# A change to a kernel

A Trainium2 kernel in Tile. Each change is traced through the code before it is run; then its result is given, and at the end why.

## The inputs

From the reference program:

~~~python
D_MODEL = 1024
BATCH = 1
SEQ = 2048
DEPTH = 1
D_INNER = D_MODEL
M_WIDTH = D_INNER // 2
M_HEADS = 4
M_HEAD_DIM = M_WIDTH // M_HEADS
H_WIDTH = D_INNER - M_WIDTH
H_GROUPS = 8
HYENA_ORDER = 2
N_DIR = 2
CHUNK = 128
FILTER_EMB = 33
FILTER_HIDDEN = 64
N_SIN = 3
DECAY_TARGET = 1e-2
FAST_DECAY_PCT = 0.3
SLOW_DECAY_PCT = 1.5
D_FF = 4 * D_MODEL
N_GATE = 2 * N_DIR * M_HEADS
EPS = 1e-6
OFF_MQ = 0
OFF_MK = OFF_MQ + M_WIDTH
OFF_HV = OFF_MK + M_WIDTH
OFF_HX1 = OFF_HV + H_WIDTH
OFF_HX2 = OFF_HX1 + H_WIDTH
N_CONV = OFF_HX2 + H_WIDTH
OFF_MV = N_CONV
OFF_MO = OFF_MV + M_WIDTH
OFF_GATE = OFF_MO + M_WIDTH
N_IN = OFF_GATE + N_GATE
kernel_name = "hybrid_mlstm_hyena_sandwich_block"
_drawn_inputs = setup_inputs
def setup_inputs(seed: int = 0) -> dict:
    key = jax.random.key(seed)
    ks = jax.random.split(key, 32)
    f32 = jnp.float32
    nrm = lambda k, shape, scale: jax.random.normal(k, shape, f32) * scale
    gain = lambda k, n: 1.0 + 0.05 * jax.random.normal(k, (n,), f32)
    i_bias = nrm(ks[6], (M_HEADS,), 0.1)
    f_bias = jnp.linspace(3.0, 6.0, M_HEADS, dtype=f32) + nrm(ks[7], (M_HEADS,), 0.1)
    i_bias_b = nrm(ks[8], (M_HEADS,), 0.1)
    f_bias_b = jnp.linspace(3.0, 6.0, M_HEADS, dtype=f32) + nrm(ks[9], (M_HEADS,), 0.1)
    return {
        "x": jax.random.normal(ks[0], (BATCH, SEQ, D_MODEL), f32),
        "norm_mix_pre": gain(ks[1], D_MODEL),
        "norm_mix_post": gain(ks[2], D_MODEL),
        "norm_mlp_pre": gain(ks[3], D_MODEL),
        "norm_mlp_post": gain(ks[4], D_MODEL),
        "w_in": nrm(ks[5], (D_MODEL, N_IN), D_MODEL ** -0.5),
        "b_gates": jnp.concatenate([i_bias, f_bias, i_bias_b, f_bias_b]),
        "conv_w": nrm(ks[10], (3, N_CONV), 3 ** -0.5),
        "conv_b": nrm(ks[11], (N_CONV,), 0.02),
        "mlstm_norm_w": gain(ks[12], M_WIDTH),
        "hyena_norm_w": gain(ks[13], H_WIDTH),
        "filt_w1": nrm(ks[14], (FILTER_EMB, FILTER_HIDDEN), FILTER_EMB ** -0.5),
        "filt_b1": nrm(ks[15], (FILTER_HIDDEN,), 0.02),
        "filt_w2": nrm(ks[16], (FILTER_HIDDEN, FILTER_HIDDEN), FILTER_HIDDEN ** -0.5),
        "filt_b2": nrm(ks[17], (FILTER_HIDDEN,), 0.02),
        "filt_w3": nrm(ks[18], (FILTER_HIDDEN, FILTER_HIDDEN), FILTER_HIDDEN ** -0.5),
        "filt_b3": nrm(ks[19], (FILTER_HIDDEN,), 0.02),
        "filt_w4": nrm(ks[20], (FILTER_HIDDEN, N_DIR * HYENA_ORDER * H_WIDTH), FILTER_HIDDEN ** -0.5),
        "filt_freq": 1.0 + 0.05 * jax.random.normal(ks[21], (N_SIN, FILTER_HIDDEN), f32),
        "filt_bias": nrm(ks[22], (HYENA_ORDER, H_WIDTH), 0.1),
        "w_out": nrm(ks[23], (D_INNER, D_MODEL), D_INNER ** -0.5),
        "w_mlp_in": nrm(ks[24], (D_MODEL, D_FF), D_MODEL ** -0.5),
        "w_mlp_out": nrm(ks[25], (D_FF, D_MODEL), D_FF ** -0.5),
    }
def setup_inputs(seed=0):
    import zlib
    import numpy as np
    out = dict(_drawn_inputs(seed))
    spreads = {}
    factors = {'filt_bias': 3.608}
    for name, (base, spread) in spreads.items():
        noise = np.random.default_rng([zlib.crc32(name.encode()), seed]).standard_normal(out[name].shape)
        drawn = base * np.exp(spread * noise) if base else spread * noise
        out[name] = __import__('jax').numpy.asarray(drawn.astype(out[name].dtype))
    for name, factor in factors.items():
        out[name] = (out[name] * factor).astype(out[name].dtype)
    return out
~~~

## The kernel

This version passes the check below. Parts that the changes do not touch are left out, as marked.

~~~python
import math
from contextlib import ExitStack
import numpy as np
import concourse.bass as bass
from concourse import mybir
F32 = mybir.dt.float32
F32R = mybir.dt.float32r
AF = mybir.ActivationFunctionType
ALU = mybir.AluOpType
AX = mybir.AxisListType
PSUM = bass.MemoryType.PSUM
DRAM = bass.MemoryType.DRAM
S = 2048
D = 1024
DFF = 4096
# ... lines 16 to 26 stand in the diff
    u = np.ascontiguousarray(x, dtype=np.float32).view(np.uint32).astype(np.uint64)
    u = (u + 0x7FF + ((u >> 12) & 1)) & 0xFFFFF000
    return u.astype(np.uint32).view(np.float32)
def _parts(x):
# ... lines 31 to 34 left out
def host_constants():
    f32 = np.float32
    tp = 2.0 * np.pi
    out = {}
    def half_dft(na):
        a = np.arange(na)[:, None]
        j = np.arange(32)[None]
        re = np.cos(tp * ((a * j) % 64) / 64)
        im = -np.sin(tp * ((a * j) % 64) / 64)
# ... lines 44 to 46 left out
    s1 = np.zeros((128, 2, 128))
    s1i = np.zeros((128, 2, 128))
# ... lines 49 to 52 left out
    for b in range(4):
        q = slice(b * 32, b * 32 + 32)
        s1[q, 0, q] = re
        s1[q, 1, q] = im
        s1i[q, 0, q] = wre.T / 4096
        s1i[q, 1, q] = wim.T / 4096
# ... lines 59 to 117 left out
    hi, lo = math.log(1e-2) / 0.3, math.log(1e-2) / 1.5
# ... lines 119 to 122 left out
    pa, pb = p % 64, p // 64
    out["c_t"] = np.ascontiguousarray(-np.stack([tn[64 * pa + 2 * g + pb] for g in range(32)], axis=1))
    return out
class Builder:
    def __init__(self, nc, tc, io, out):
        self.nc, self.tc, self.io, self.out = nc, tc, io, out
        self.pe, self.dve, self.act, self.pool = nc.tensor, nc.vector, nc.scalar, nc.gpsimd
    def mm3(self, ps, w, x, first, last):
        pe = self.pe
        if not isinstance(x, tuple):
            pe.matmul(ps, w, x, start=first, stop=last)
            return
        pe.matmul(ps, w[1], x[0], start=first, stop=False)
        pe.matmul(ps, w[0], x[1], start=False, stop=False)
        pe.matmul(ps, w[0], x[0], start=False, stop=last)
    def split(self, hi, lo, src, eng_lo=None, eng_hi=None):
        eng_hi = eng_hi or self.act
        if eng_hi is self.act:
            self.act.copy(hi, src)
        else:
            eng_hi.tensor_copy(hi, src)
        (eng_lo or self.dve).tensor_tensor(lo, src, hi.bitcast(F32), ALU.subtract)
    def operand(self, wk, src, name, bufs, eng_lo=None, eng_hi=None):
        if name not in SPLIT:
            return src
        hi = wk.tile(list(src.shape), F32R, tag="hi" + name, name="hi", bufs=bufs)
        lo = wk.tile(list(src.shape), F32R, tag="lo" + name, name="lo", bufs=bufs)
        self.split(hi, lo, src, eng_lo, eng_hi)
        return hi, lo
    def stage_const(self, wk, name, src, shape, bufs):
        parts = name in SPLIT
        t = wk.tile(shape + [256 if parts else 128], F32R if parts else F32, tag="c" + name, name="c" + name, bufs=bufs)
        if parts:
            self.pool.dma_start(t, src)
        else:
            self.load(t, src)
        return t
    @staticmethod
    def pick(name, c):
        return (c[:, 0:128], c[:, 128:256]) if name in SPLIT else c
    @staticmethod
    def skew(n, lag, early, late, cost=1.0):
        held = {}
        for i in range(n + lag):
            if i < n:
                held[i] = early(i)
            if i >= lag:
                late(i - lag, held.pop(i - lag))
            yield cost
    @staticmethod
    def weave(*parts):
        live = [[g, n, 0.0] for g, n in parts]
        while live:
            p = min(live, key=lambda q: q[2] / q[1])
            try:
                p[2] += next(p[0])
            except StopIteration:
                live.remove(p)
    def load(self, out, in_):
        self.nc.sync.dma_start(out, in_)
    def store(self, out, in_):
        self.nc.scalar.dma_start(out, in_)
    def rstd(self, pool, ss, n, w, tag):
        sd = pool.tile([128, w], F32, tag=tag + "_sd", name=tag + "_sd")
        self.act.activation(sd, ss, AF.Sqrt, scale=1.0 / n, bias=self.eps)
        r = pool.tile([128, w], F32, tag=tag + "_r", name=tag + "_r")
        self.dve.reciprocal(r, sd)
        return r
    def build(self):
        tc, nc = self.tc, self.nc
        with ExitStack() as c:
            cp = c.enter_context(tc.tile_pool(name="cp", bufs=1))
            dr = c.enter_context(tc.tile_pool(name="dr", bufs=1, space=DRAM))
# ... lines 196 to 205 left out
            self.ks = [dt([32, 64, 2, 512], f"ks{o}") for o in range(2)]
            self.kn = [dt([1, 512], f"kn{o}") for o in range(2)]
            self.vp = [dt([16, 128, 512], f"vp{i}") for i in range(3)]
            self.qk = [dt([4, 128, S], f"qk{i}") for i in range(2)]
# ... lines 210 to 217 stand in the diff
            with ExitStack() as c2:
                self.weave((self.filters(c2), 100), (self.normalise(c2), 40))
            with ExitStack() as c2:
                self.weave((self.project_hyena(c2), 260), (self.spectra(c2), 50))
            with ExitStack() as c2:
# ... lines 223 to 230 stand in the diff
        hs.close()
        yield from self.gates()
        with ExitStack() as c:
            yield from self.mlstm(c)
    def filters(self, c):
        tc, nc, io = self.tc, self.nc, self.io
        pe, dve, act, pool = self.pe, self.dve, self.act, self.pool
        if True:
            kp = c.enter_context(tc.tile_pool(name="kp", bufs=1, side="right"))
            wk = c.enter_context(tc.tile_pool(name="kwk", bufs=2, side="right"))
            ps = c.enter_context(tc.tile_pool(name="kps", bufs=6, space=PSUM))
            w1 = kp.tile([66, 128], F32, name="w1")
            w23 = kp.tile([128, 2, 128], F32, name="w23")
            pool.memset(w1, 0.0)
            pool.memset(w23, 0.0)
            bf = kp.tile([128, 6], F32, name="bf")
            for i in range(2):
                o = 64 * i
                self.load(w1[33 * i:33 * i + 33, o:o + 64], io["filt_w1"])
                self.load(w23[o:o + 64, 0, o:o + 64], io["filt_w2"])
                self.load(w23[o:o + 64, 1, o:o + 64], io["filt_w3"])
# ... lines 252 to 257 stand in the diff
                for q in range(4):
                    cs = slice(q * 512, q * 512 + 512)
                    rows = 66 if n == 0 else 128
                    if n == 0:
                        self.load(hid[0:66, cs], io["c_z"][:, cs])
                    pt = ps.tile([128, 512], F32, tag="k", name="pt")
                    pe.matmul(pt, w, hid[0:rows, cs], start=True, stop=True)
# ... lines 265 to 276 stand in the diff
            self.load(w4f[0:64], io["filt_w4"][:, 0:1024])
            self.load(w4f[64:128], io["filt_w4"][:, 1024:2048])
            w4 = self.operand(kp, w4f, "w4", 1)
            delta = kp.tile([128, 512], F32, name="delta")
            self.load(delta, io["c_delta"][0].partition_broadcast(128))
            tcol = kp.tile([128, 32], F32, name="tcol")
            self.load(tcol, io["c_t"])
            s1k = self.pick("s1k", self.stage_const(kp, "s1k", io["c_s1k"], [128], 1))
            hv = hid.rearrange("p (a b) -> p b a", b=64)
# ... lines 286 to 292 left out
            def filt(i):
                g, o = divmod(i, 2)
                lg = lt[g % NB]
                if o == 0:
                    for e in range(2):
                        rows = slice(64 * e, 64 * e + 64)
                        src = hv[rows, 2 * g:2 * g + 2, :]
                        hi = lg[0][rows, :, 32 * e:32 * e + 32]
                        dve.tensor_copy(hi, src)
                        if parts:
                            dve.tensor_tensor(lg[1][rows, :, 32 * e:32 * e + 32], src, hi.bitcast(F32), ALU.subtract)
                    ew[g] = wk.tile([128, 512], F32, tag="ew", name="ew")
                    act.activation(ew[g], delta, AF.Exp, scale=tcol[:, g:g + 1])
                lw = tuple(e.rearrange("p b a -> p (b a)") for e in lg)
                pt = ps.tile([128, 512], F32, tag="k", name="pt")
                cs = slice(512 * o, 512 * o + 512)
                if parts:
                    self.mm3(pt, lw, (w4[0][:, cs], w4[1][:, cs]), True, True)
                else:
                    self.mm3(pt, lw[0], w4[:, cs], True, True)
                kt = wk.tile([128, 512], F32, tag="kt", name="kt", bufs=3)
                dve.tensor_tensor(kt, pt, ew[g], ALU.mult)
                if g == 0:
                    fb = wk.tile([1, 512], F32, tag="ew", name="fb")
                    self.load(fb, io["filt_bias"][o:o + 1, :])
                    dve.tensor_tensor(kt[0:1], kt[0:1], fb, ALU.add)
                return self.operand(wk, kt, "s1k", 3, eng_lo=pool)
            def spread(i, x):
                g, o = divmod(i, 2)
                p2 = ps.tile([128, 512], F32, tag="k", name="p2")
                self.mm3(p2, s1k, x, True, True)
                if o == 0:
                    ew["st"] = wk.tile([128, 2, 512], F32, tag="kst", name="kst", bufs=2)
                st = ew["st"]
                act.copy(st[:, o], p2)
                if o == 1:
                    for q in range(4):
                        self.store(self.dk[:, 32 * q + g, :, :], st[32 * q:32 * q + 32])
            ew = {}
            yield from self.skew(64, 2, filt, spread, 1.4)
    def spectra(self, c):
        tc, io = self.tc, self.io
        dve, act, pool = self.dve, self.act, self.pool
        wk = c.enter_context(tc.tile_pool(name="k2", bufs=2, side="right"))
        ps = c.enter_context(tc.tile_pool(name="k2ps", bufs=2, space=PSUM))
        grp = {}
        def read(i):
            j, o = divmod(i, 2)
            if o == 0:
                grp["c"] = self.stage_const(wk, "s2k", io["c_s2k"][j], [128], 2)
                grp["rd"] = wk.tile([128, 2, 512], F32, tag="krd", name="krd")
                self.load(grp["rd"], self.dk[j])
            return grp["c"], self.operand(wk, grp["rd"][:, o, :], "s2k", 2, eng_hi=dve)
        def spectrum(i, cx):
            j, o = divmod(i, 2)
            pt = ps.tile([128, 512], F32, tag="k", name="pt")
            self.mm3(pt, self.pick("s2k", cx[0]), cx[1], True, True)
            so = wk.tile([128, 512], F32, tag="kso", name="kso")
            act.copy(so, pt)
            if j == 0:
                self.store(self.kn[o], so[64:65])
                dve.memset(so[64:65], 0.0)
# ... lines 355 to 370 stand in the diff
            ho = hi[:, 4 * half:4 * half + 4, c0:c0 + 128]
            self.act.copy(ho, pt)
            self.dve.tensor_tensor(lo[:, 4 * half:4 * half + 4, c0:c0 + 128], pt, ho.bitcast(F32), ALU.subtract)
    def normalise(self, c):
        tc, io = self.tc, self.io
        wk = c.enter_context(tc.tile_pool(name="nwk", bufs=2, side="right"))
        ps = c.enter_context(tc.tile_pool(name="nps", bufs=2, space=PSUM))
        wb = wk.tile([128, D], F32, tag="wb", name="wb", bufs=1)
        self.load(wb, io["norm_mix_pre"].partition_broadcast(128))
# ... lines 380 to 382 left out
        for t in range(16):
            xt = wk.tile([128, D], F32, tag="xt", name="xt", bufs=2)
            self.load(xt, io["x"][0, 128 * t:128 * t + 128, :])
            xn = self.norm_tile(wk, xt, wb, "pre")
            self.transpose_split(ps, xn, *self.hn[t // 4], 128 * (t % 4))
            yield 2.0
    def weights(self, wk, c0, n):
        wv = self.io["w_in"].rearrange("(k p) c -> p k c", p=128)
        out = []
        for q in range(2):
            wf = wk.tile([128, 4, n], F32, tag="wf", name="wf")
            self.load(wf, wv[:, 4 * q:4 * q + 4, c0:c0 + n])
            w = [wk.tile([128, 4, n], F32R, tag=f"w{e}", name=f"w{e}", bufs=4) for e in range(2)]
            self.split(w[0], w[1], wf)
            out.append(w)
        return lambda k: (out[k // 4][0][:, k % 4, :], out[k // 4][1][:, k % 4, :])
    def project_hyena(self, c):
        tc, nc, io = self.tc, self.nc, self.io
        pe, dve, act, pool = self.pe, self.dve, self.act, self.pool
        hn, cw = self.hn, self.cw
        wk = c.enter_context(tc.tile_pool(name="pwk", bufs=2, side="right"))
        ps = c.enter_context(tc.tile_pool(name="pps", bufs=4, space=PSUM))
        pt2 = c.enter_context(tc.tile_pool(name="ptr", bufs=2, space=PSUM))
        grp = {}
        def block(i):
            ct, b = 8 + i // 4, i % 4
            if b == 0:
                grp["w"] = self.weights(wk, 128 * ct, 128)
# ... lines 411 to 428 left out
        def turn(i, yp):
# ... lines 430 to 433 left out
            for hg in range(4):
# ... lines 435 to 437 left out
                st = wk.tile([128, 4, 128], F32, tag="vst", name="vst")
# ... lines 439 to 441 left out
    def project_rest(self, c):
        tc, nc, io = self.tc, self.nc, self.io
        pe, dve, act, pool = self.pe, self.dve, self.act, self.pool
        hn, cw = self.hn, self.cw
        ps = c.enter_context(tc.tile_pool(name="pps2", bufs=3, space=PSUM))
        wk = c.enter_context(tc.tile_pool(name="rwk", bufs=2, side="right"))
# ... lines 448 to 458 left out
        for ct in range(8):
            w = self.weights(wk, 128 * ct, 128)
            us = []
# ... lines 462 to 487 left out
        grp = {}
# ... lines 489 to 498 left out
        def turn(i, yc):
# ... lines 500 to 503 left out
            st = wk.tile([128, 4, 128], F32, tag="vst", name="vst")
            dve.tensor_copy(st, pt)
            c0 = 128 * (ct % 4)
            self.store(self.vo[ct // 4][512 * b:512 * b + 512, c0:c0 + 128].rearrange("(q p) c -> p q c", p=128), st)
        yield from self.skew(32, 1, block, turn, 5.6)
    def gates(self):
        tc, nc, io, dt = self.tc, self.nc, self.io, self.dt
# ... lines 511 to 514 left out
        with ExitStack() as c:
            gp = c.enter_context(tc.tile_pool(name="gp", bufs=1))
            ps = c.enter_context(tc.tile_pool(name="gps", bufs=1, space=PSUM))
            T = lambda name, shape=(128, 128): gp.tile(list(shape), F32, name=name)
# ... lines 519 to 523 left out
            for kind in range(2):
                g = T(f"gin{kind}")
                for d in range(2):
                    r0 = d * 8 + kind * 4
# ... lines 528 to 557 left out
            st = T("st", (128, 2))
            dve.tensor_copy(st[:, 0:1], bc[:, 127:128])
            dve.tensor_tensor(st[:, 1:2], bc[:, 127:128], cm[:, 127:128], ALU.add)
            self.store(st_d, st)
# ... lines 562 to 565 left out
            dve.tensor_tensor_scan(mr[:, 1:17], sr[:, :, 0], sr[:, :, 1], 0.0, ALU.add, ALU.max)
            ms = T("ms", (128, 2))
            for i in range(2):
                self.store(m_d[i], mr[:, i:i + 16])
                self.load(ms[:, i:i + 1], m_d[i].rearrange("a c -> (a c)").unsqueeze(1))
# ... lines 571 to 574 left out
            act.activation(quant[:, 1, :], mt, AF.Exp, scale=-1.0, bias=ms[:, 0:1])
            dve.tensor_tensor(tmp, bc, mt, ALU.add)
            act.activation(quant[:, 2, :], tmp, AF.Exp, scale=-1.0)
            dve.tensor_tensor(gm, bc[:, 127:128], ms[:, 1:2], ALU.subtract)
            act.activation(quant[:, 3, :], r, AF.Exp, bias=gm)
            dve.tensor_scalar(quant[:, 3, :], quant[:, 3, :], KSCALE, None, ALU.mult)
            act.activation(dc, gm, AF.Exp, bias=ms[:, 0:1])
            self.store(de_d, dc)
            self.load(self.decay, de_d.rearrange("a b -> (a b)").partition_broadcast(128))
# ... lines 584 to 595 left out
            mo = T("mo")
            dve.tensor_copy(mo, pt)
            self.store(self.mrow, mo)
            yield 5.0
# ... lines 600 to 618 stand in the diff
        def weighted(d, g):
            pt = ps.tile([128, 4, 128], F32, tag="kt", name="ptk")
            for i in range(4):
# ... lines 622 to 624 left out
            c0 = 64 * d + 16 * h + 4 * g
            dve.tensor_tensor(kw, pt, self.qt[:, 3, c0:c0 + 4].unsqueeze(2).to_broadcast([128, 4, 128]), ALU.mult)
# ... lines 627 to 629 left out
        for step in range(15):
# ... lines 631 to 633 left out
            for d in range(2):
                ch = step if d == 0 else 15 - step
                pv = ps.tile([128, 129], F32, tag="kv", name="pv", bufs=2)
                pe.matmul(pv, kws[d, ch // 4][:, ch % 4, :], v[:, ch, :], start=True, stop=True)
                col = 64 * d + 16 * h + step
                nxt = ch + 1 if d == 0 else ch - 1
# ... lines 640 to 648 stand in the diff
            g, i = divmod(ch, 4)
            if i == 0:
                mb = grp["mb"] = wk.tile([128, 2, 4, 128], F32, tag="mb", name="mb", bufs=2)
# ... lines 652 to 657 stand in the diff
            cs = slice(128 * ch, 128 * ch + 128)
            for d in range(2):
                col = 64 * d + 16 * h + ch
                act.activation(mb[:, d, i, :], mb[:, d, i, :], AF.Exp, scale=-1.0, bias=self.qt[:, 0, col:col + 1])
            pS = ps.tile([128, 128], F32, tag="kt", name="pS")
            pe.matmul(pS, k[:, cs], q[:, cs], start=True, stop=True)
            pm = wk.tile([128, 2, 128], F32, tag="pm", name="pm", bufs=4)
            dve.scalar_tensor_tensor(pm, pS.unsqueeze(1).to_broadcast([128, 2, 128]), KSCALE, mb[:, :, i, :],
                                     ALU.mult, ALU.mult)
            pb = ps.tile([128, 2, 129], F32, tag="kv", name="pb", bufs=2)
            bs = wk.tile([128, 2, 129], F32, tag="bs", name="bs", bufs=4)
            for d in range(2):
                col = 64 * d + 16 * h + ch
                pe.matmul(pb[:, d, :], q[:, cs], sts[d][:, ch, :], start=True, stop=True)
# ... lines 672 to 680 stand in the diff
            num = grp["num"]
            pa = ps.tile([128, 2, 129], F32, tag="ab", name="pa")
            for d in range(2):
                pe.matmul(pa[:, d, :], pm[:, d, :], v[:, ch, :], start=True, stop=True)
            dve.tensor_tensor(num[:, i], pa, bs, ALU.add)
# ... lines 686 to 690 left out
            dve.scalar_tensor_tensor(den, nd, -1.0, nd, ALU.mult, ALU.max)
            dve.tensor_tensor(den, den, ex, ALU.max)
            dve.reciprocal(den, den)
            nv = num[:, :, :, 0:128]
# ... lines 695 to 701 stand in the diff
            sq = wk.tile([128, 4, 128], F32, tag="sq", name="sq", bufs=1)
            act.activation(sq, ht[:, 4 * g:4 * g + 4, :], AF.Square)
# ... lines 704 to 710 stand in the diff
        wk, ps = pools
        d1 = [dt([32, 128, 512], f"d1{o}") for o in range(2)]
        d2 = [dt([32, 128, 512], f"d2{o}") for o in range(2)]
        s1 = self.stage_const(wk, "s1", io["c_s1"], [128, 2], 1)
        s1i = self.stage_const(wk, "s1i", io["c_s1i"], [128, 2], 1)
        def bank(name):
            return ps.tile([128, 512], F32, tag="h", name=name)
        def pair(tag, bufs=2):
            return wk.tile([128, 2, 512], F32, tag=tag, name=tag, bufs=bufs)
        def first(o, h, u):
            st = pair("st")
            for r in range(2):
                pt = bank("p1")
                self.mm3(pt, self.pick("s1", s1[:, r]), u, True, True)
                act.copy(st[:, r, :], pt)
            for b in range(4):
                r0 = 32 * b + 2 * h
                self.store(d1[o][:, r0:r0 + 2, :], st[32 * b:32 * b + 32])
        def fetch(h):
            ut = wk.tile([128, 512], F32, tag="us", name="ut")
            self.load(ut, self.vp[0][h])
            return self.operand(wk, ut, "s1", 2, eng_lo=pool)
        yield from self.skew(16, 1, fetch, lambda h, u: first(0, h, u), 1.7)
        for o in range(2):
            grp = {}
            def product(j):
                e = j % 2
                if e == 0:
                    grp["rd"] = pair("rd")
                    self.load(grp["rd"], d1[o][j:j + 2].rearrange("j p c -> p j c"))
                c2 = self.stage_const(wk, "s2", io["c_s2"][j], [128], 2)
                ci = self.stage_const(wk, "s2i", io["c_s2i"][j], [128], 5)
# ... lines 743 to 747 left out
                x = self.operand(wk, grp["rd"][:, e, :], "s2", 2)
                pu = bank("pu")
                self.mm3(pu, self.pick("s2", c2), x, True, True)
                us = wk.tile([128, 512], F32, tag="us", name="us")
                act.activation(us[0:64], pu[64:128], AF.Copy, scale=-1.0)
                act.copy(us[64:128], pu[0:64])
                zz = wk.tile([128, 512], F32, tag="zz", name="zz", bufs=4)
                dve.tensor_tensor(zz, pu, kk[:, 0, :], ALU.mult)
                dve.tensor_tensor(us, us, kk[:, 1, :], ALU.mult)
                pool.tensor_tensor(zz, zz, us, ALU.add)
                return ci, self.operand(wk, zz, "s2i", 4)
            def back(j, cx):
                e = j % 2
                if e == 0:
                    grp["so"] = pair("st")
                so = grp["so"]
                pi = bank("pi")
                self.mm3(pi, self.pick("s2i", cx[0]), cx[1], True, True)
                act.copy(so[:, e, :], pi)
                if e == 1:
# ... lines 768 to 802 stand in the diff
            junk = wk.tile([128, 512], F32, tag="junk2", name="junk2", bufs=1)
            self.act.activation(junk, src[e], AF.Square, accum_out=ss[:, e:e + 1])
        s1 = wk.tile([128, 1], F32, tag=tag + "s1", name="ps1")
        self.dve.tensor_tensor(s1, ss[:, 0:1], ss[:, 1:2], ALU.add)
        r = self.rstd(wk, s1, D, 1, tag)
        for e in range(2):
# ... lines 809 to 838 stand in the diff
                for e in range(2):
                    cs = slice(512 * e, 512 * e + 512)
                    for k in range(8):
                        self.mm3(po[e], (yh[0][:, k, :], yh[1][:, k, :]), (wo[0][:, k, cs], wo[1][:, k, cs]),
# ... lines 843 to 850 stand in the diff
        with ExitStack() as c:
            wp = c.enter_context(tc.tile_pool(name="mwp", bufs=1))
            wk = c.enter_context(tc.tile_pool(name="mlwk", bufs=2))
            ps = c.enter_context(tc.tile_pool(name="mlps", bufs=2, space=PSUM))
            wb = wp.tile([128, D], F32, name="wb1")
            self.load(wb, io["norm_mlp_pre"].partition_broadcast(128))
# ... lines 857 to 914 stand in the diff
def kernel(**inputs):
    import concourse.bacc as _bacc
    import concourse.tile as _tile
    from concourse.bass_utils import run_bass_kernel_spmd as _run
    nc = _bacc.Bacc("TRN2", target_bir_lowering=False, num_devices=1)
    arrays, io = {}, {}
    host = {n: np.ascontiguousarray(inputs[n]) for n in _INS}
    host.update(host_constants())
    for name, a in host.items():
        full = f"in_{name}_dram"
        arrays[full] = a
        io[name] = nc.dram_tensor(full, a.shape, mybir.dt.from_np(a.dtype), kind="ExternalInput").ap()
    out = nc.dram_tensor("out_0_dram", (1, S, D), F32, kind="ExternalOutput").ap()
# ... lines 928 to 931 left out
~~~

## The check

Each version is built for the chip and then run in the instruction-level simulator with its race detector on. The run must end, and the outputs must be finite and agree with the reference within bounds. A version can fail by a data race, a semaphore race, a deadlock, NaN or inf, wrong values, a read of memory that it has not written, or a refusal by the build. The simulator fills memory that was never written with NaN and refuses most reads of bytes that still belong to an earlier tile. Tile gives a tile its slot at its first write; tiles of one tag take their slots in the order in which the code first writes them, while other ready work may be reordered; a deadlock over slots is found when the kernel is built.

## Change 1, to the kernel above

~~~diff
--- before.py
+++ after.py
@@ -16,11 +16,8 @@
 NIN = 3600
 EPS = 1e-6
 KSCALE = 128.0 ** -0.5
-PI_IN = 3.1415925
 MAGIC = 12582912.0
-TWO_PI_1 = 6.28125
-TWO_PI_2 = 0.0019350051879882812
-TWO_PI_3 = 3.0199159819567e-07
+TWO_PI = 6.283185005187988
 BIG = 1e30
 SPLIT = {"s1k", "w4", "s2k"}
 def _round_f32r(x):
@@ -210,8 +207,8 @@
             self.vo = [dt([S, 512], f"vo{i}") for i in range(2)]
             self.gd = dt([16, S], "gd")
             self.mrow = dt([128, 128], "mrow")
-            self.y = dt([S, D], "y")
-            self.x1 = dt([S, D], "x1")
+            self.ym = dt([S, 512], "ym")
+            self.x1 = dt([16, 128, D], "x1")
             hs = c.enter_context(ExitStack())
             hp = hs.enter_context(tc.tile_pool(name="hp", bufs=1))
             self.hn = [[hp.tile([128, 8, 512], F32R, name=f"hn{b}{e}") for e in range(2)] for b in range(4)]
@@ -223,8 +220,10 @@
                 hyp = (c2.enter_context(tc.tile_pool(name="hwk", bufs=2, side="right")),
                        c2.enter_context(tc.tile_pool(name="hps", bufs=4, space=PSUM)))
                 self.weave((self.chain(hs), 500), (self.hyena(hyp), 221))
-            self.out_proj()
-            self.mlp()
+            hp = c.enter_context(tc.tile_pool(name="hmp", bufs=1))
+            hm = self.hm_tiles(hp)
+            self.out_proj(hm)
+            self.mlp(hp, hm)
     def chain(self, hs):
         with ExitStack() as c:
             yield from self.project_rest(c)
@@ -252,6 +251,7 @@
                 for n in range(3):
                     self.load(bf[o:o + 64, n:n + 1], io[f"filt_b{n + 1}"].unsqueeze(1))
                     self.load(bf[o:o + 64, 3 + n:4 + n], io["filt_freq"][n].unsqueeze(1))
+            dve.tensor_scalar(bf[:, 3:6], bf[:, 3:6], 1.0 / (2.0 * math.pi), None, ALU.mult)
             hid = kp.tile([128, S], F32, name="hid")
             for n in range(3):
                 w = w1 if n == 0 else w23[:, n - 1, :]
@@ -265,12 +265,9 @@
                     yv = wk.tile([128, 512], F32, tag="kt", name="yv", bufs=3)
                     dve.tensor_scalar(yv, pt, bf[:, n:n + 1], bf[:, 3 + n:4 + n], ALU.add, ALU.mult)
                     kv = wk.tile([128, 512], F32, tag="ew", name="kv")
-                    dve.tensor_scalar(kv, yv, 1.0 / (2.0 * math.pi), MAGIC, ALU.mult, ALU.add)
-                    dve.tensor_scalar(kv, kv, MAGIC, None, ALU.subtract)
-                    for cst in (TWO_PI_1, TWO_PI_2, TWO_PI_3):
-                        dve.scalar_tensor_tensor(yv, kv, -cst, yv, ALU.mult, ALU.add)
-                    dve.tensor_scalar(yv, yv, PI_IN, -PI_IN, ALU.min, ALU.max)
-                    act.activation(hid[:, cs], yv, AF.Sin)
+                    dve.tensor_scalar(kv, yv, MAGIC, None, ALU.add)
+                    dve.scalar_tensor_tensor(yv, kv, MAGIC, yv, ALU.subtract, ALU.subtract)
+                    act.activation(hid[:, cs], yv, AF.Sin, scale=-TWO_PI)
                     yield 1.0
             dve.memset(hid[64:128, 0:1], 0.0)
             w4f = wk.tile([128, 1024], F32, name="w4f", tag="kst", bufs=2)
@@ -355,16 +352,16 @@
             for e in range(2):
                 self.store(self.ks[o][j, :, e, :], so[64 * e:64 * e + 64])
         yield from self.skew(64, 1, read, spectrum, 0.7)
-    def norm_tile(self, wk, xt, wb, tag):
+    def norm_tile(self, wk, xt, wb, tag, bufs=2):
         ss = wk.tile([128, 1], F32, tag=tag + "ss", name="ss")
-        xn = wk.tile([128, D], F32, tag=tag + "xn", name="xn")
+        xn = wk.tile([128, D], F32, tag=tag + "xn", name="xn", bufs=bufs)
         self.act.activation(xn, xt, AF.Square, accum_out=ss)
         r = self.rstd(wk, ss, D, 1, tag)
         self.dve.scalar_tensor_tensor(xn, xt, r, wb, ALU.mult, ALU.mult)
         return xn
-    def transpose_split(self, ps, xn, hi, lo, c0, tag="tp"):
+    def transpose_split(self, ps, xn, hi, lo, c0, bufs=2):
         for half in range(2):
-            pt = ps.tile([128, 4, 128], F32, tag=tag, name="ptp")
+            pt = ps.tile([128, 4, 128], F32, tag="tp", name="ptp", bufs=bufs)
             for q in range(4):
                 k = 4 * half + q
                 self.pe.transpose(pt[:, q, :], xn[:, 128 * k:128 * k + 128], self.eye)
@@ -600,19 +597,25 @@
     def mlstm(self, c):
         self.mwk = c.enter_context(self.tc.tile_pool(name="mwk", bufs=2))
         self.mps = c.enter_context(self.tc.tile_pool(name="mps", bufs=1, space=PSUM))
+        heads = [self.mlstm_states(h) for h in range(4)]
+        self.mhead = {}
+        yield from heads[0]
         for h in range(4):
-            yield from self.mlstm_head(h)
-    def mlstm_head(self, h):
+            nxt = heads[h + 1] if h < 3 else iter(())
+            for cost in self.mlstm_outputs(h):
+                yield cost + next(nxt, 0.0)
+            yield from nxt
+    def mlstm_states(self, h):
         nc, wk, ps = self.nc, self.mwk, self.mps
         pe, dve, act, pool = self.pe, self.dve, self.act, self.pool
-        q = wk.tile([128, S], F32, tag="q", name="q", bufs=1)
-        self.load(q, self.qk[0][h])
-        k = wk.tile([128, S], F32, tag="k", name="k", bufs=1)
+        q = wk.tile([128, S], F32, tag="q", name="q")
+        k = wk.tile([128, S], F32, tag="k", name="k")
         self.load(k, self.qk[1][h])
-        v = wk.tile([128, 16, 129], F32, tag="v", name="v", bufs=1)
+        v = wk.tile([128, 16, 129], F32, tag="v", name="v")
         self.load(v[:, :, 0:128], self.vo[0][:, 128 * h:128 * h + 128].rearrange("(c p) d -> p c d", p=128))
         pool.memset(v[:, :, 128:129], 1.0)
-        sts = [wk.tile([128, 16, 129], F32, tag=f"st{d}", name=f"st{d}", bufs=1) for d in range(2)]
+        self.load(q, self.qk[0][h])
+        sts = [wk.tile([128, 16, 129], F32, tag=f"st{d}", name=f"st{d}") for d in range(2)]
         pool.memset(sts[0][:, 0, :], 0.0)
         pool.memset(sts[1][:, 15, :], 0.0)
         kws = {}
@@ -640,9 +643,12 @@
                 dve.scalar_tensor_tensor(sts[d][:, nxt, :], sts[d][:, ch, :], self.decay[:, col:col + 1], pv,
                                          ALU.mult, ALU.add)
             yield 0.7
+        self.mhead[h] = q, k, v, sts
+    def mlstm_outputs(self, h):
+        nc, wk, ps = self.nc, self.mwk, self.mps
+        pe, dve, act, pool = self.pe, self.dve, self.act, self.pool
+        q, k, v, sts = self.mhead.pop(h)
         ht = wk.tile([128, 16, 128], F32, tag="ht", name="ht", bufs=1)
-        o = wk.tile([128, 16, 128], F32, tag="o", name="o", bufs=1)
-        self.load(o, self.vo[1][:, 128 * h:128 * h + 128].rearrange("(c p) d -> p c d", p=128))
         mv = self.mrow.rearrange("(d r) t -> d r t", d=2)
         grp = {}
         def scores(ch):
@@ -652,6 +658,8 @@
                 for d in range(2):
                     r0 = 16 * h + 4 * g
                     self.load(mb[:, d], mv[d, r0:r0 + 4, :].partition_broadcast(128))
+                o = grp["o"] = wk.tile([128, 4, 128], F32, tag="o", name="o")
+                self.load(o, self.vo[1][512 * g:512 * g + 512, 128 * h:128 * h + 128].rearrange("(c p) d -> p c d", p=128))
                 pool.affine_select(mb[:, 0], mb[:, 0], [[0, 4], [1, 128]], ALU.is_ge, BIG, base=0, channel_multiplier=-1)
                 pool.affine_select(mb[:, 1], mb[:, 1], [[0, 4], [-1, 128]], ALU.is_ge, BIG, base=0, channel_multiplier=1)
             mb = grp["mb"]
@@ -672,9 +680,9 @@
             for d in range(2):
                 col = 64 * d + 16 * h + ch
                 act.activation(bs[:, d, :], pb[:, d, :], AF.Copy, scale=self.qt[:, 1, col:col + 1])
-            return pm, bs
+            return pm, bs, grp["o"]
         def values(ch, pb):
-            pm, bs = pb
+            pm, bs, o = pb
             g, i = divmod(ch, 4)
             if i == 0:
                 grp["num"] = wk.tile([128, 4, 2, 129], F32, tag="num", name="num", bufs=2)
@@ -695,7 +703,7 @@
             dve.tensor_tensor(nv, nv, den.unsqueeze(3).to_broadcast([128, 4, 2, 128]), ALU.mult)
             hs = ht[:, 4 * g:4 * g + 4, :]
             pool.tensor_tensor(hs, num[:, :, 0, 0:128], num[:, :, 1, 0:128], ALU.add)
-            pool.tensor_tensor(hs, hs, o[:, 4 * g:4 * g + 4, :], ALU.mult)
+            pool.tensor_tensor(hs, hs, o, ALU.mult)
         yield from self.skew(16, 2, scores, values, 1.1)
         ss = wk.tile([128, 16], F32, tag="ss", name="ss")
         for g in range(4):
@@ -704,7 +712,7 @@
             dve.tensor_reduce(ss[:, 4 * g:4 * g + 4], sq, AX.X, ALU.add)
         r = self.rstd(wk, ss, 128, 16, "mr")
         dve.tensor_tensor(ht, ht, r.unsqueeze(2).to_broadcast([128, 16, 128]), ALU.mult)
-        self.store(self.y[:, 128 * h:128 * h + 128].rearrange("(c p) d -> p c d", p=128), ht)
+        self.store(self.ym[:, 128 * h:128 * h + 128].rearrange("(c p) d -> p c d", p=128), ht)
     def hyena(self, pools):
         nc, io, tc, dt = self.nc, self.io, self.tc, self.dt
         pe, dve, act, pool = self.pe, self.dve, self.act, self.pool
@@ -768,35 +776,22 @@
                     for b in range(4):
                         self.store(d2[o][:, 32 * b + j - 1:32 * b + j + 1, :], so[32 * b:32 * b + 32])
             yield from self.skew(32, 3, product, back, 1.7)
+            if o == 1:
+                self.d2 = d2[1]
+                return
             def gate(h):
                 rd = pair("rd")
                 self.load(rd, d2[o][2 * h:2 * h + 2].rearrange("r p c -> p r c"))
                 xg = wk.tile([128, 512], F32, tag="us", name="xg")
-                self.load(xg, self.vp[1 + o][h])
+                self.load(xg, self.vp[1][h])
                 py = bank("py")
                 for r in range(2):
                     x = self.operand(wk, rd[:, r, :], "s1i", 2)
                     self.mm3(py, self.pick("s1i", s1i[:, r]), x, r == 0, r == 1)
                 zt = wk.tile([128, 512], F32, tag="zz", name="zt", bufs=4)
                 dve.tensor_tensor(zt, py, xg, ALU.mult)
-                return self.operand(wk, zt, "s1", 2, eng_lo=pool) if o == 0 else zt
-            def again(h, u):
-                if o == 0:
-                    first(1, h, u)
-                    return
-                zt = u
-                sq = wk.tile([128, 512], F32, tag="us", name="sq")
-                act.activation(sq, zt, AF.Square)
-                ss = wk.tile([128, 8], F32, tag="hss", name="hss")
-                dve.tensor_reduce(ss, sq.rearrange("p (g c) -> p g c", c=64), AX.X, ALU.add)
-                rr = self.rstd(wk, ss, 64, 8, "hr")
-                yt = wk.tile([128, 8, 64], F32, tag="zz", name="yt", bufs=4)
-                dve.tensor_tensor(yt, zt.rearrange("p (g c) -> p g c", c=64),
-                                  rr.unsqueeze(2).to_broadcast([128, 8, 64]), ALU.mult)
-                yv = self.y.rearrange("(a h b) c -> h b a c", a=32, h=16)
-                for b in range(4):
-                    self.store(yv[h, b][:, 512:1024], yt[32 * b:32 * b + 32].rearrange("p g c -> p (g c)"))
-            yield from self.skew(16, 2, gate, again, 2.6 if o else 3.4)
+                return self.operand(wk, zt, "s1", 2, eng_lo=pool)
+            yield from self.skew(16, 2, gate, lambda h, u: first(1, h, u), 3.4)
     def post(self, wk, src, wb, res, out_t, tag):
         ss = wk.tile([128, 2], F32, tag=tag + "ss", name="pss")
         for e in range(2):
@@ -809,30 +804,56 @@
             cs = slice(512 * e, 512 * e + 512)
             self.dve.scalar_tensor_tensor(out_t[:, cs], src[e], r, wb[:, cs], ALU.mult, ALU.mult)
         self.pool.tensor_tensor(out_t, out_t, res, ALU.add)
-    def out_proj(self):
+    def rows(self, ap, h):
+        v = ap.rearrange("(a h b) c -> h b a c", a=32, h=16)
+        return [v[h, b] for b in range(4)]
+    def out_proj(self, hm):
         tc, nc, io = self.tc, self.nc, self.io
         pe, dve, act, pool = self.pe, self.dve, self.act, self.pool
         with ExitStack() as c:
             wp = c.enter_context(tc.tile_pool(name="owp", bufs=1))
             wk = c.enter_context(tc.tile_pool(name="owk", bufs=2))
             ps = c.enter_context(tc.tile_pool(name="ops", bufs=2, space=PSUM))
+            s1i = self.stage_const(wp, "s1i", io["c_s1i"], [128, 2], 1)
             wo = [wp.tile([128, 8, D], F32R, name=f"wo{e}") for e in range(2)]
             wb = wp.tile([128, D], F32, name="wbo")
             self.load(wb, io["norm_mix_post"].partition_broadcast(128))
-            yw = wp.tile([128, D], F32, name="yw")
-            self.load(yw[:, 0:512], io["mlstm_norm_w"].partition_broadcast(128))
-            self.load(yw[:, 512:1024], io["hyena_norm_w"].partition_broadcast(128))
-            for k in range(8):
-                wf = wk.tile([128, D], F32, tag="wf", name="wf")
+            wb1 = wp.tile([128, D], F32, name="wbm")
+            self.load(wb1, io["norm_mlp_pre"].partition_broadcast(128))
+            yw = wp.tile([128, 8], F32, name="yw")
+            for i, n in enumerate(("mlstm_norm_w", "hyena_norm_w")):
+                self.load(yw[:, 4 * i:4 * i + 4], io[n].rearrange("(k p) -> p k", p=128))
+            def weight(k):
+                wf = wk.tile([128, D], F32, tag="x1", name="wf")
                 self.load(wf, io["w_out"][128 * k:128 * k + 128, :])
-                self.split(wo[0][:, k, :], wo[1][:, k, :], wf, eng_lo=pool)
-            for t in range(16):
-                rows = slice(128 * t, 128 * t + 128)
-                yt = wk.tile([128, D], F32, tag="yt", name="yt")
-                self.load(yt, self.y[rows, :])
+                act.activation(wo[0][:, k, :], wf, AF.Copy, scale=yw[:, k:k + 1])
+                dve.scalar_tensor_tensor(wo[1][:, k, :], wf, yw[:, k:k + 1], wo[0][:, k, :].bitcast(F32),
+                                         ALU.mult, ALU.subtract)
+            def gate(h):
+                rd = wk.tile([128, 2, 512], F32, tag="rd", name="rd")
+                self.load(rd, self.d2[2 * h:2 * h + 2].rearrange("r p c -> p r c"))
+                xg = wk.tile([128, 512], F32, tag="xg", name="xg")
+                self.load(xg, self.vp[2][h])
+                yt = wk.tile([128, D], F32, tag="yt", name="yt", bufs=3)
+                for b, src in enumerate(self.rows(self.ym, h)):
+                    self.load(yt[32 * b:32 * b + 32, 0:512], src)
+                py = ps.tile([128, 512], F32, tag="py", name="py", bufs=1)
+                for r in range(2):
+                    x = self.operand(wk, rd[:, r, :], "s1i", 2)
+                    self.mm3(py, self.pick("s1i", s1i[:, r]), x, r == 0, r == 1)
+                zt = yt[:, 512:1024]
+                dve.tensor_tensor(zt, py, xg, ALU.mult)
+                act.activation(xg, zt, AF.Square)
+                ss = wk.tile([128, 8], F32, tag="hss", name="hss")
+                dve.tensor_reduce(ss, xg.rearrange("p (g c) -> p g c", c=64), AX.X, ALU.add)
+                rr = self.rstd(wk, ss, 64, 8, "hr")
+                zg = zt.rearrange("p (g c) -> p g c", c=64)
+                pool.tensor_tensor(zg, zg, rr.unsqueeze(2).to_broadcast([128, 8, 64]), ALU.mult)
+                return yt
+            def project(h, yt):
                 xt = wk.tile([128, D], F32, tag="xt", name="xt")
-                self.load(xt, io["x"][0, rows, :])
-                pool.tensor_tensor(yt, yt, yw, ALU.mult)
+                for b, src in enumerate(self.rows(io["x"][0], h)):
+                    self.load(xt[32 * b:32 * b + 32, :], src)
                 yh = [wk.tile([128, 8, 128], F32R, tag=f"yh{e}", name=f"yh{e}") for e in range(2)]
                 self.transpose_split(ps, yt, yh[0], yh[1], 0)
                 po = [ps.tile([128, 512], F32, tag=f"po{e}", name=f"po{e}") for e in range(2)]
@@ -843,8 +864,22 @@
                                  k == 0, k == 7)
                 x1 = wk.tile([128, D], F32, tag="x1", name="x1")
                 self.post(wk, po, wb, xt, x1, "po")
-                self.store(self.x1[rows, :], x1)
-    def mlp(self):
+                self.store(self.x1[h], x1)
+                return self.norm_tile(wk, x1, wb1, "mp", 1) if h < 8 else None
+            def prepare(h, xn):
+                if h < 8:
+                    self.transpose_split(ps, xn, *hm[h // 4], 128 * (h % 4))
+            for k in range(8):
+                weight(k)
+            yts, xns = {}, {}
+            for i in range(18):
+                if i < 16:
+                    yts[i] = gate(i)
+                if 1 <= i < 17:
+                    xns[i - 1] = project(i - 1, yts.pop(i - 1))
+                if i >= 2:
+                    prepare(i - 2, xns.pop(i - 2))
+    def mlp(self, hp, hm):
         tc, nc, io = self.tc, self.nc, self.io
         pe, dve, act, pool = self.pe, self.dve, self.act, self.pool
         FC = 2
@@ -857,58 +892,72 @@
             wb2 = wp.tile([128, D], F32, name="wb2")
             self.load(wb2, io["norm_mlp_post"].partition_broadcast(128))
             w1v = io["w_mlp_in"].rearrange("(k p) f -> p k f", p=128)
+            def up(fc, hm):
+                gh, gl, w2 = [], [], []
+                for f in range(FC):
+                    ff = fc * FC + f
+                    wf = wk.tile([128, 8, 128], F32, tag="wf", name="wf")
+                    self.load(wf, w1v[:, :, 128 * ff:128 * ff + 128])
+                    w1 = [wk.tile([128, 8, 128], F32R, tag=f"w1{e}", name=f"w1{e}") for e in range(2)]
+                    self.split(w1[0], w1[1], wf, eng_lo=pool)
+                    wf = wk.tile([128, D], F32, tag="wf", name="wf2")
+                    self.load(wf, io["w_mlp_out"][128 * ff:128 * ff + 128, :])
+                    w2.append([wk.tile([128, D], F32R, tag=f"w2{f}{e}", name=f"w2{e}", bufs=1 + (f == 0))
+                               for e in range(2)])
+                    self.split(w2[f][0], w2[f][1], wf, eng_lo=pool)
+                    gh.append(wk.tile([128, 1024], F32R, tag=f"gh{f}", name="gh", bufs=1 + (f == 0)))
+                    gl.append(wk.tile([128, 1024], F32R, tag=f"gl{f}", name="gl", bufs=1 + (f == 0)))
+                    for b in range(2):
+                        cs = slice(512 * b, 512 * b + 512)
+                        pt = ps.tile([128, 512], F32, tag="h1", name="h1")
+                        for k in range(8):
+                            self.mm3(pt, (w1[0][:, k, :], w1[1][:, k, :]), (hm[b][0][:, k, :], hm[b][1][:, k, :]),
+                                     k == 0, k == 7)
+                        rl = wk.tile([128, 512], F32, tag="rl", name="rl")
+                        act.activation(rl, pt, AF.Relu)
+                        dve.tensor_tensor(rl, rl, rl, ALU.mult)
+                        self.split(gh[f][:, cs], gl[f][:, cs], rl)
+                return gh, gl, w2
+            def down(fc, t, g, acc):
+                gh, gl, w2 = g
+                ts = slice(128 * t, 128 * t + 128)
+                for e in range(2):
+                    cs = slice(512 * e, 512 * e + 512)
+                    po = ps.tile([128, 512], F32, tag="mo", name="mo", bufs=3)
+                    for f in range(FC):
+                        self.mm3(po, (gh[f][:, ts], gl[f][:, ts]), (w2[f][0][:, cs], w2[f][1][:, cs]),
+                                 f == 0, f == FC - 1)
+                    if fc == 0:
+                        dve.tensor_copy(acc[t][:, e, :], po)
+                    else:
+                        dve.tensor_tensor(acc[t][:, e, :], acc[t][:, e, :], po, ALU.add)
+            def finish(h, acc):
+                xt = wk.tile([128, D], F32, tag="xt", name="xr", bufs=1)
+                self.load(xt, self.x1[h])
+                ot = wk.tile([128, D], F32, tag="mpxn", name="ot")
+                self.post(wk, (acc[:, 0, :], acc[:, 1, :]), wb2, xt, ot, "fo")
+                for b, dst in enumerate(self.rows(self.out[0], h)):
+                    self.store(dst, ot[32 * b:32 * b + 32, :])
+            def prepare(h, hm):
+                xt = wk.tile([128, D], F32, tag="xt", name="xt", bufs=1)
+                self.load(xt, self.x1[h])
+                xn = self.norm_tile(wk, xt, wb, "mp")
+                self.transpose_split(ps, xn, *hm[(h % 8) // 4], 128 * (h % 4), bufs=1)
+            n = 32 // FC
             for half in range(2):
-                hm = [wp.tile([128, 8, 1024], F32R, tag=f"hm{e}", name=f"hm{e}") for e in range(2)]
-                acc = wp.tile([128, 8, 2, 512], F32, tag="acc", name="acc")
-                for t in range(8):
-                    r0 = 1024 * half + 128 * t
-                    xt = wk.tile([128, D], F32, tag="xt", name="xt", bufs=1)
-                    self.load(xt, self.x1[r0:r0 + 128, :])
-                    xn = self.norm_tile(wk, xt, wb, "mp")
-                    self.transpose_split(ps, xn, hm[0], hm[1], 128 * t)
-                for fc in range(32 // FC):
-                    gh, gl, w2 = [], [], []
-                    for f in range(FC):
-                        ff = fc * FC + f
-                        wf = wk.tile([128, 8, 128], F32, tag="wf", name="wf")
-                        self.load(wf, w1v[:, :, 128 * ff:128 * ff + 128])
-                        w1 = [wk.tile([128, 8, 128], F32R, tag=f"w1{e}", name=f"w1{e}") for e in range(2)]
-                        self.split(w1[0], w1[1], wf, eng_lo=pool)
-                        wf = wk.tile([128, D], F32, tag="wf", name="wf2")
-                        self.load(wf, io["w_mlp_out"][128 * ff:128 * ff + 128, :])
-                        w2.append([wk.tile([128, D], F32R, tag=f"w2{f}{e}", name=f"w2{e}", bufs=1 + (f == 0)) for e in range(2)])
-                        self.split(w2[f][0], w2[f][1], wf, eng_lo=pool)
-                        gh.append(wk.tile([128, 1024], F32R, tag=f"gh{f}", name="gh", bufs=1 + (f == 0)))
-                        gl.append(wk.tile([128, 1024], F32R, tag=f"gl{f}", name="gl", bufs=1 + (f == 0)))
-                        for b in range(2):
-                            cs = slice(512 * b, 512 * b + 512)
-                            pt = ps.tile([128, 512], F32, tag="h1", name="h1")
-                            for k in range(8):
-                                self.mm3(pt, (w1[0][:, k, :], w1[1][:, k, :]), (hm[0][:, k, cs], hm[1][:, k, cs]),
-                                         k == 0, k == 7)
-                            rl = wk.tile([128, 512], F32, tag="rl", name="rl")
-                            act.activation(rl, pt, AF.Relu)
-                            dve.tensor_tensor(rl, rl, rl, ALU.mult)
-                            self.split(gh[f][:, cs], gl[f][:, cs], rl)
+                acc = [wp.tile([128, 2, 512], F32, tag=f"acc{t}", name=f"acc{t}") for t in range(8)]
+                for fc in range(n):
+                    g = up(fc, hm)
+                    if fc == n - 1 and half == 0:
+                        hm = self.hm_tiles(hp)
+                        for t in range(8):
+                            prepare(8 + t, hm)
                     for t in range(8):
-                        ts = slice(128 * t, 128 * t + 128)
-                        for e in range(2):
-                            cs = slice(512 * e, 512 * e + 512)
-                            po = ps.tile([128, 512], F32, tag="mo", name="mo", bufs=3)
-                            for f in range(FC):
-                                self.mm3(po, (gh[f][:, ts], gl[f][:, ts]), (w2[f][0][:, cs], w2[f][1][:, cs]),
-                                         f == 0, f == FC - 1)
-                            if fc == 0:
-                                dve.tensor_copy(acc[:, t, e, :], po)
-                            else:
-                                dve.tensor_tensor(acc[:, t, e, :], acc[:, t, e, :], po, ALU.add)
-                for t in range(8):
-                    r0 = 1024 * half + 128 * t
-                    xt = wk.tile([128, D], F32, tag="xt", name="xr", bufs=1)
-                    self.load(xt, self.x1[r0:r0 + 128, :])
-                    ot = wk.tile([128, D], F32, tag="mpxn", name="ot")
-                    self.post(wk, (acc[:, t, 0, :], acc[:, t, 1, :]), wb2, xt, ot, "fo")
-                    self.store(self.out[0, r0:r0 + 128, :], ot)
+                        down(fc, t, g, acc)
+                        if fc == n - 1:
+                            finish(8 * half + t, acc[t])
+    def hm_tiles(self, hp):
+        return [[hp.tile([128, 8, 512], F32R, tag=f"hm{b}{e}", name=f"hm{b}{e}") for e in range(2)] for b in range(2)]
 _INS = ["x", "norm_mix_pre", "norm_mix_post", "norm_mlp_pre", "norm_mlp_post", "w_in", "b_gates", "conv_w", "conv_b",
         "mlstm_norm_w", "hyena_norm_w", "filt_w1", "filt_b1", "filt_w2", "filt_b2", "filt_w3", "filt_b3", "filt_w4",
         "filt_freq", "filt_bias", "w_out", "w_mlp_in", "w_mlp_out"]
~~~

### Trace

1. The hunks in order.
 - Constants: one `TWO_PI` replaces the three-part reduction.
 - DRAM: `ym` [2048,512] replaces `y`; `x1` becomes [16,128,1024].
 - `build`: pool `hmp` and `hm_tiles` come before `out_proj(hm)` and `mlp(hp, hm)`.
 - `filters`: `bf[:, 3:6]` is scaled; a new Sin argument is used.
 - `norm_tile` and `transpose_split` take `bufs`.
 - `mlstm`: states and outputs become separate generators; q, k, v, st0, st1 get two slots; `o` is [128,4,128] per group.
 - `hyena`: returns after the second `product`/`back` pass and leaves `self.d2`.
 - `out_proj`: gate, norm, projection and the MLP pre-norm of blocks 0 to 7, over tags x1, rd, xg, yt, mpxn, tp, py, po0, po1.
 - `mlp`: `up`, `down`, `finish`, `prepare`; separate `acc{t}`; hm in four tiles.

2. Sine. With t = (pt+b)·freq/2π, `kv` is t+MAGIC, so kv-MAGIC is round(t). The second instruction gives round(t)-t. `scale=-TWO_PI` gives 2π(t-round(t)), the same angle. The bound is 0.5·6.283185005 = 3.1415925, which is the old clamp `PI_IN`. The constant is short by 3.0e-7, hence at most 1.5e-7 in the angle. `bf[:, 3:6]` has all rows loaded by the two trips of i before the scaling. Closed.

3. Generators in `mlstm`. `yield from heads[0]` runs to the end and sets `mhead[0]`. For h=0, each yield of outputs(0) advances heads[1] one trip. The output skew yields 18 times and the printed state loop 15; whatever is left is drained by `yield from nxt`, so `mhead[1]` exists before outputs(1) pops it. For h=3, `next(iter(()), 0.0)` returns 0.0. No KeyError and no missed state.

4. Slots of q, k, v, sts. heads[2] first runs inside outputs(1), after every access of head 0 has been emitted. Its tiles take head 0's slots, and head 1 holds the others. Neither waits on later work of the other. Column 0 of `st0`, column 15 of `st1` and the 129th column of `v` are memset per head; `nxt` runs 1..15 and 14..0. Every element read is written.

5. Could `o` be replaced before use? `scores(0)` makes o0, `scores(4)` o1 at trip 4, `values(3)` reads o0 at trip 5, and `scores(8)` needs o0's slot at trip 8. The tile travels in the tuple `pm, bs, grp["o"]`, so `values(3)` gets the tile of scores(3), group 0. Its rows are 512g to 512g+511, matching `ht[:, 4g:4g+4]`. Closed.

6. Space beside hyena. The doubled tiles take 2·(8192+8192+3·8256) = 82304. Others: ht 8192, o 4096, mb 8192, pm 4096, bs about 4224, num about 8256, sq 2048. That gives about 121 KB before kw. The visible right-hand tags add roughly 35 KB. The kw and kk slot counts are left out; tens of KiB remain under 208 KiB. PSUM: kt 1, kv 2, ab 1 and h 4 make 8 banks, as before. PSUM tiles of the two heads share kt and kv, but each is written and read within one call.

7. Hyena hand-over. For o=0, `vp[1+o]` was `vp[1]`; the new `vp[1]` agrees. For o=1 the old gate used `vp[2]`, and `out_proj` reads `self.vp[2][h]`. `self.d2 = d2[1]` is set after the skew has stored all of j=0..31. `operand` with names s1, s1i, s2 and s2i returns its source, since SPLIT holds only s1k, w4, s2k; matmuls stay F32 on both sides.

8. Row mapping. `rows` splits token = 64a+4h+b, partition 32b+a, the old store's mapping. `ym`, `x` and `out` go through the same function, so block h holds the same tokens everywhere; `x1[h]` keeps it. Norm and projection are per token. For h=15, b=3, a=31 the token is 1984+60+3 = 2047, in range.

9. Folded norm weights. `yw[p,k]` is weight 128k+p; columns 0..3 mLSTM, 4..7 Hyena. Row 128k+p of `w_out` is scaled by it. ACT writes the high part as F32R, then VectorE forms wf·yw minus it. The load's source steps 128 elements: 512 small descriptors per load, well under 65,535; the Trainium skill's page "DMA: Bandwidth & Descriptors" calls a strided last dim one descriptor per element, slow rather than wrong.

10. Gate engines. `py` has two start-to-stop matmuls in one bank, with start at r=0 only. VectorE reads it once, with `xg` in SBUF. `pool.tensor_tensor(zg, ...)` touches SBUF only. `yt[:, 0:512]` gets four 32-row loads and the other half comes from `zt`; all 128 rows are written before the transposes. PSUM: tp 2 + py 1 + po0 2 + po1 2 = 7 banks.

11. Suspicion: `mpxn` has one slot in `out_proj`. At i=2, `project(1)` makes xn1 before `prepare(0)` has transposed xn0. Does this lock? The Square into xn1 needs xn0 released, hence prepare(0)'s transposes. These need xn0, `eye` and tp slots. The tp tiles ahead of them belong to `project(1)` and are read by its copies into `yh`, none of which touch xn1. The PE work of project(1) does not read xn1 either. The copies into `hm` need only pt. So there is no cycle: the transposes are ready and may be scheduled ahead of the blocked Square. The same holds to i=8 (xn7 waits for xn6); from i=9 no xn is made, and `prepare(7)` runs there. Closed on dependencies.

12. Other slots there. yt has three slots, two live. x1 has two: x1(1) waits on its norm, which waits on prepare(0); x1(2) takes x1(0)'s slot, free by then. `xns[8]` is None and prepare skips it.

13. Space in `out_proj`, bytes. hmp 4·16384 = 65536. owp: 1024+65536+4096+4096+32 = 74784. owk: x1 8192, rd 8192, xg 4096, yt 12288, xt 8192, yh 16384, mpxn 4096, junk2 2048, ten small tags 640: 64128. Total 204448, against about 212,800: about 8,350 left for `cp`. Its lines are left out; visible use is eye 512, qt 2048, decay 512, conv weights near 320 and eps, about 3.5 KB. It fits on what can be inferred, with about 5 KB over.

14. MLP space. hm 65536 moves from wp to hmp; acc stays 8·4096 = 32768; wk tags keep their sizes. PSUM: h1 2, mo 3, tp 1 = 6.

15. MLP order. In half 0 at fc=15, `up` emits the last reads of the old hm, then new tiles are filled by prepare(8..15) with (h%8)//4 = 0,0,0,0,1,1,1,1. The new writes wait on up(15), which does not wait on them. The matmuls of the remaining downs read gh, gl and w2 only. Half 1 reads the new hm. `acc{t}` of half 1 is first written at fc=0, after `finish` of half 0 was emitted. `xt` with one slot serves the prepares, then the finishes, each closing within its call. `ot` and `xn` share mpxn with two slots. `hm[b]` covers blocks 4b..4b+3, and `gh[:, ts]` for t matches block 8half+t.

16. Weighing. No wrong index, missing writer or cycle was found. The riskiest new access is the one-slot xn in `out_proj`, closed by `prepare` depending only on the old xn and tp; next is the `out_proj` space, where unseen `cp` tiles must stay under about 8,350 bytes. The forecast is that the version passes.

Verdict before the run: it passes the check (chance of passing: 82 in 100).

### Result

The version passed the check.

## Why change 1 passed

A near version read memory that it had not written, or went out of bounds:

~~~text
RuntimeError: Attempt to read data for sbuf tensor wo0_11508 (id: 1838) accessed memory that's potentially conflicting with
  - kw0_10780 (line 627, 
~~~

From that version to this one:

~~~diff
--- before.py
+++ after.py
@@ -831,7 +831,4 @@
                                          ALU.mult, ALU.subtract)
             def gate(h):
-                if h < 4:
-                    weight(2 * h)
-                    weight(2 * h + 1)
                 rd = wk.tile([128, 2, 512], F32, tag="rd", name="rd")
                 self.load(rd, self.d2[2 * h:2 * h + 2].rearrange("r p c -> p r c"))
@@ -873,4 +870,6 @@
                 if h < 8:
                     self.transpose_split(ps, xn, *hm[h // 4], 128 * (h % 4))
+            for k in range(8):
+                weight(k)
             yts, xns = {}, {}
             for i in range(18):
~~~

`project(0, ...)` runs at i=1 and its k loop reads `wo[0][:, k, cs]` and `wo[1][:, k, cs]` for all eight k. The version is safe because `for k in range(8): weight(k)` stands before `for i in range(18)`, so all eight slices of both `wo` tiles have their writers in the code before the first matmul that reads them.

The near version called `weight(2 * h)` and `weight(2 * h + 1)` inside `gate(h)` for h < 4. At i=1 only gate(0) and gate(1) had been called, so slices 0 to 3 were written. project(0) also read slices 4 to 7, whose writers came only in gate(2) and gate(3), at i=2 and i=3. Those bytes still belonged to an earlier tile.

The message fits: a read of `wo0` met bytes of `kw0`, the mLSTM tile. It names the tensor but not the slice; k=4 in project(0) is the likely first one.

The deciding rule comes from the check: most reads of bytes that still belong to an earlier tile are refused, and so was this read of `wo0`. The code gives the order. Tile orders a read after the writes already in the code, and cannot tie it to a writer that comes later.

On a chip. No chip run of this version is shown, and a pass in the simulator leaves that open.

The trace in hindsight. The forecast was right. The decision rested on step 11, the one-slot `mpxn`, and step 13, the space sum. Both recount: 65536 + 74784 + 64128 = 204448, leaving about 8,350.

The place where the near version broke was not traced. Step 9 names who writes `wo` but never sets the eight `weight(k)` calls against project(0) at i=1, and step 12 leaves out that `wf` shares tag x1. Step 16's absence of a missing writer is true, though for `wo` no step had closed it.

Steps 6 and 13 rested on left-out lines and an estimate for the remaining tiles; the pass settles that both fit, and that the build finds no slot cycle in steps 11 and 12.

To carry over. When weight preparation is moved into or out of a software-pipelined loop, list which slices have been written when the first consumer call appears in the code, and compare that with the full range its inner loop reads.
